# A change to a kernel

A Trainium2 kernel in raw Bass. Each change is traced through the code before it is run; then its result is given, and at the end why.

## The inputs

From the reference program:

~~~python
D_MODEL = 1024
BATCH = 1
SEQ = 256
DEPTH = 1
CHUNK = 64
MEM_LEN = 256
FOX_HEADS = 8
FOX_HEAD_DIM = 64
FOX_WIDTH = FOX_HEADS * FOX_HEAD_DIM
POOL_WIDTH = D_MODEL - FOX_WIDTH
POOL_WINDOWS = (2, 4, 8, 16)
POOL_GROUPS = len(POOL_WINDOWS)
POOL_GROUP_DIM = POOL_WIDTH // POOL_GROUPS
IN_COLS = 3 * FOX_WIDTH + POOL_WIDTH + FOX_HEADS
MEM_HEADS = 4
MEM_HEAD_DIM = 128
MEM_WIDTH = MEM_HEADS * MEM_HEAD_DIM
D_FF = ((-(-8 * D_MODEL // 3) + 255) // 256) * 256
Q_BLOCK = 128
EPS = 1e-6
DEPTH_2 = 2
N_A_LAYERS = DEPTH_2 // 2
N_B_LAYERS = DEPTH_2 - N_A_LAYERS
HEAD_DIM = 64
N_HEADS = D_MODEL // (2 * HEAD_DIM)
D_FF_2 = 2816
CONV_WIDTH = 3
NORM_EPS = 1e-6
_drawn_inputs = setup_inputs
def setup_inputs(seed=0):
    out = dict(first_inputs(seed))
    for name, value in second_inputs(seed + 1).items():
        if name != "x":
            out[name + "_2"] = value
    return out
def setup_inputs(seed=0):
    import zlib
    import numpy as np
    out = dict(_drawn_inputs(seed))
    spreads = {}
    factors = {'g_q_fox': 3.135,
     'g_k_fox': 3.151,
     'g_mem_q': 6.713,
     'g_mem_kv': 4.337,
     'g_q_mem': 6.553,
     'g_k_mem': 6.325,
     'g_ffn': 5.26,
     'kv_norm_g_2': 28.392,
     'attn_subln_g_2': 39.512,
     'norm_g_2': 6.601,
     'attn_lambda_2': 8.0}
    for name, (base, spread) in spreads.items():
        noise = np.random.default_rng([zlib.crc32(name.encode()), seed]).standard_normal(out[name].shape)
        drawn = base * np.exp(spread * noise) if base else spread * noise
        out[name] = __import__('jax').numpy.asarray(drawn.astype(out[name].dtype))
    for name, factor in factors.items():
        out[name] = (out[name] * factor).astype(out[name].dtype)
    return out
~~~

## The kernel

This version passes the check below. Parts that the changes do not touch are left out, as marked.

~~~python
import math
from contextlib import ExitStack
import numpy as np
import concourse.bass as bass
from concourse import mybir
F32 = mybir.dt.float32
F32R = mybir.dt.float32r
ALU = mybir.AluOpType
ACT = mybir.ActivationFunctionType
AX = mybir.AxisListType
P = 128
S = 256
TOKS = S // P
D = 1024
KD = D // P
HALF = 512
FOX_H, FOX_DH = 8, 64
MEM_H, MEM_DH = 4, 128
DIFF_H, DIFF_DH = 8, 64
FF = 2816
FJ = FF // 256
WINDOWS = (2, 4, 8, 16)
EPS = 1e-6
NEG = -1.0e37
RING = 3
UNIT = 2048
U_IN, U_MK, U_OUT, U_MV0, U_MQ, U_MV1, U_MO = 0, 8, 10, 14, 15, 17, 18
U_FFN = (20, 65, 126, 171, 232)
U_CIN, U_COUT = 110, 122
U_K, U_Q0, U_V0, U_Q1, U_V1, U_O = 216, 220, 222, 224, 226, 228
UNITS = 277
SQUARES = 4
GROUPS = SQUARES + 3
FFN_OPS = [("N0a", 0), ("N0b", 0), ("N1a", 0), ("N1b", 0)]
FFN_OPS += [(_n, 0) for _n in ("P1", "P2", "P5", "P6", "P3", "P7")] + [("D0", 0), ("P4", 0), ("D1", 0)]
for _p in range(1, SQUARES):
    FFN_OPS += [("P1", _p), ("P5", _p), ("P6", _p), ("P3", _p), ("P7", _p), ("Da", _p - 1), ("P2", _p), ("P4", _p),
                ("Db", _p - 1)]
# ... lines 39 to 46 stand in the diff
    return 32 * (len(ADDED_T4) * f + ADDED_T4.index(p) + 1)
def down_block(name, p):
    return {"D0": 0, "D1": 1, "Da": 2 * p + 2, "Db": 2 * p + 3, "DN2": FJ - 1}[name]
def is_second(d):
    return d % 2 == 1 and 3 <= d < FJ - 1
def is_product(u):
    return any(u0 <= u < u0 + FFN_UNITS and FFN_OPS[u - u0][0][0] == "P" for u0 in U_FFN)
LOADED = [u for u in range(UNITS) if not is_product(u)]
LOAD = {u: i for i, u in enumerate(LOADED)}
APART = (U_CIN + 1,) + tuple(u + 1 for u in U_FFN)
def home(u):
    return RING if u in APART else u % RING
XT_ORDER = [("x", 8), ("mq", 8), ("ffn0", 8), ("ffn1", 8), ("cin", 8),
            ("cout", 8), ("ffn2", 8), ("ffn3", 8), ("ffn4", 8)]
XT = {}
TD = {}
_x = _t = 0
for _n, _c in XT_ORDER:
    XT[_n], TD[_n] = _x, _t
    if _n == "cout":
        _x += _c
    else:
        _x += TOKS * _c
        _t += TOKS * _c // 2
CHUNKS = dict(XT_ORDER)
ST = {n: i for i, n in enumerate(["h0", "mem", "h1", "h2", "h3", "y0", "h4", "y1", "h5", "y2", "h6", "y3",
                                  "h7", "y4", "h8", "y5"])}
MEAN = {n: 4.0 if n in ("y0", "y2", "y3", "y5") else 1.0 for n in ST}
TOK1 = {n: i + 1 for i, n in enumerate(["ffn1", "cin", "ffn3", "q", "out"])}
H_UP = {n: i for i, n in enumerate(["mq", "ffn0", "ffn1", "cin", "ffn2", "ffn3", "q", "ffn4", "out"])}
def raw_slot(u):
    return LOAD[u] % RING
def h_ready(reader, t, half):
    return 4 * H_UP[reader] + 2 * t + half + 1
G_N2, G_CONV, G_ROWS1 = 0, 96, 120
G_MIX, G_MEMKV, G_MEMQ, G_FFN, G_KV, G_POOL, G_SUB, G_QF, G_KF, G_QM, G_KM = (
    120, 128, 136, 144, 152, 160, 164, 165, 166, 167, 168)
G_ROWS2 = 49
G_ONE = 169
def n2(layer, i):
    return G_N2 + (layer * 6 + i) * KD
def build(nc, a, out):
    lambda_init = 0.8 - 0.6 * math.exp(-0.3)
    SUB_M = 1.0 / (1.0 - lambda_init) ** 2
    slopes = [2.0 ** (-8.0 * (h + 1) / DIFF_H) for h in range(DIFF_H)]
    ctx = ExitStack()
    with ctx:
        def sb(name, shape, dt=F32):
            return ctx.enter_context(nc.sbuf_tensor(name, shape, dt))
        def sem(name):
            return ctx.enter_context(nc.semaphore(name))
        raw = [sb(f"w_raw{s}", [P, UNIT]) for s in range(RING)]
        whi = [sb(f"w_hi{s}", [P, UNIT], F32R) for s in range(RING)]
        wlo = [sb(f"w_lo{s}", [P, UNIT], F32R) for s in range(RING)]
        xhi = sb("xt_hi", [P, KD, S], F32R)
        xlo = sb("xt_lo", [P, KD, S], F32R)
        h = sb("h", [P, TOKS, D])
        nat = sb("nat", [P, TOKS, D])
        Z = sb("Z", [P, TOKS, 4 * HALF])
        QT = sb("QT", [P, 8, S])
        KT = sb("KT", [P, 8, S])
        VD = sb("VD", [P, TOKS, D])
        memKT = VD[:, 0, :].rearrange("p (c t) -> p c t", c=MEM_H)
        memV = VD[:, 1, :].rearrange("p (t c) -> p t c", t=TOKS)
        yhi = sb("mem_T_hi", [P, KD, S], F32R)
        ylo = sb("mem_T_lo", [P, KD, S], F32R)
        whi.append(yhi[:, :, :].rearrange("p k t -> p (k t)"))
        wlo.append(ylo[:, :, :].rearrange("p k t -> p (k t)"))
        ahi = sb("act_hi", [P, 2 * S], F32R)
        alo = sb("act_lo", [P, 2 * S], F32R)
        ahi1 = sb("act1_hi", [P, 2 * S], F32R)
        alo1 = sb("act1_lo", [P, 2 * S], F32R)
        def act_parts(d):
            return (ahi1, alo1) if is_second(d) else (ahi, alo)
        work = sb("work", [P, 4096])
        junk = sb("junk", [P, HALF])
        tmp = sb("tmp", [P, TOKS, HALF])
        gpost = sb("gpost", [P, D])
        gains = sb("gains", [P, 176])
        grow1, grow2 = VD[:, 0, 0:P], VD[:, 0, P:2 * P]
# ... lines 127 to 165 left out
        WB = {"B11": Z[:, 0, :], "B12": Z[:, 1, :], "B21": QT[:, :, :].rearrange("p c t -> p (c t)"),
              "B22": nat[:, :, :].rearrange("p t c -> p (t c)")}
        WT = {"T1": KT[:, :, :].rearrange("p c t -> p (c t)"), "T2": VD[:, :, :].rearrange("p t c -> p (t c)"),
              "T3": WB["B12"]}
        WT["T4"] = WT["T2"]
        OPERAND = {"P1": "B11", "P2": "B21", "P3": "B22", "P4": "T4", "P5": "T1", "P6": "T2", "P7": "T3"}
# ... lines 172 to 213 left out
        t_ok = sem("weight_sums_ready")
# ... lines 215 to 237 left out
        tok1_half = sem("down_sum_tok1_first_half_done")
        def sum_done(reader, u_last, t, half):
            if t == 0:
                return tok0_done, 2 * H_UP[reader] + half + 1
            if half:
                return w_used, u_last + 1
            if reader in TOK1:
                return tok1_half, TOK1[reader]
            return w_used, u_last - 1 if reader == "ffn2" else u_last
        mq_tok0 = sem("memory_queries_tok0_done")
        ev_a, ev_d = sem("group_evacuated_tok0"), sem("group_evacuated_tok1")
        hn_sq, hn_sum, hn_r, hn_x = sem("head_squared"), sem("head_summed"), sem("head_rstd"), sem("head_normed")
        ht, ht_a, ht_d = sem("heads_turned"), sem("heads_T_bank0_out"), sem("heads_T_bank1_out")
        wf_hi_s, wf_lo_s = sem("wf_hi_written"), sem("wf_lo_written")
        f_done, f_raw, f_out = sem("f_product"), sem("f_product_out"), sem("f_logit_out")
        f_act, f_log = sem("f_exp_ln"), sem("f_log_ready")
        c_done, c_out, c_hi = sem("cumsum_done"), sem("cumsum_out"), sem("cumsum_hi_written")
        logf_0, sel_ok = sem("log_f_zeroed"), sem("selectors_ready")
        pt_done, pt_out = sem("pool_turned"), sem("pool_T_out")
        mixed_ok, py_done = sem("pool_mixed"), sem("pool_product")
        mixed16_ok, pads16_ok = sem("widest_window_mixed"), sem("widest_window_pads_zero")
        at_s, at_x, at_e, at_r, at_c, at_v = (sem("scores_done"), sem("row_max_ready"),
                                                    sem("exp_done"), sem("probs_turned"), sem("probs_T_out"),
                                                    sem("values_done"))
        at_o, at_a = sem("attention_out"), sem("diff_probs_ready")
        pads_ok = sem("pool_pads_zero")
        eps_l = sem("eps_sum2_ready")
        kv_t, kv_hi, kv_lo = sem("kv_chunks_turned"), sem("kv_T_hi_written"), sem("kv_T_lo_written")
        q_t, q_hi, q_lo = sem("q_chunks_turned"), sem("q_T_hi_written"), sem("q_T_lo_written")
        ao_t, ao_hi, ao_lo = sem("head_pair_turned"), sem("head_pair_T_hi_written"), sem("head_pair_T_lo_written")
        qz_ok = sem("query_halves_zeroed")
        lam_ok = sem("lambda_ready")
        gate_ok, act_ok, act_t, act_hi, act_lo = (sem("gate_ready"), sem("act_ready"), sem("act_turned"),
                                                  sem("act_hi_written"), sem("act_lo_written"))
        conv_p, conv_t, conv_u, conv_c, conv_x = (sem("conv_product_ready"), sem("conv_turned"), sem("conv_u_out"),
                                                  sem("conv_taps_summed"), sem("conv_x_ready"))
        dve_step, pool_step = sem("dve_step"), sem("pool_step")
        out_done = sem("out_written")
        block = ctx.enter_context(nc.Block())
        M_S, M_X, M_E, M_R = FOX_H, 2 * FOX_H, 2 * FOX_H, FOX_H
        D_S, D_X, D_E, D_R = M_S + MEM_H, M_X + MEM_H, M_E + 2 * MEM_H, M_R + MEM_H
        HT_QF, HT_KF, HT_KM, HT_QM, HT_KD, HT_QD = 0, 1, 2, 3, 4, 6
        FEED_U, FEED_B = (1, 2, 5, 6), (3, 4, 7, 8)
        EV_IN, EV_MEMKV, EV_CIN, EV_K, EV_Q0, EV_V0, EV_Q1, EV_V1 = 0, 4, 6, 12, 14, 15, 16, 17
        EV_P = EV_IN + 3
        SLOTS = ((2, 3), (3, 2), (1, 1), (2, 1), (1, 1), (2, 1), (1, 1), (1, 3))
        HN_D = 5
        FILL_Q, FILL_V = ((3, 3), (3, 4)), ((2, 3), (3, 3), (2, 1), (2, 0))
        @block.sync
        def _(sp):
            def load(u, parts):
                if LOAD[u] >= RING:
                    before = LOADED[LOAD[u] - RING]
                    sp.wait_ge(*((w_lo, before - 1) if before > 1 else (w0_lo, 4 * before + 4)))
                for dst, src in parts:
                    sp.dma_start(dst, src).then_inc(w_loaded[raw_slot(u)], 16)
            def k_unit(u, w, k0, col):
                v = w.rearrange("(k p) f -> p k f", p=P)
                r = raw[raw_slot(u)][:, :].rearrange("p (k c) -> p k c", k=4)
                load(u, [(r[:, i:i + 2, :], v[:, k0 + i:k0 + i + 2, col:col + HALF]) for i in (0, 2)])
            def block_in(name, p, w_gu):
                gu = w_gu.rearrange("(k p) f -> p k f", p=P)
                k0, col = 4 * (name[1] == "2"), 512 + 512 * p + FF * (name[2] == "2")
                r = WB[name].rearrange("p (k c) -> p k c", k=4)
                for i in (0, 2):
                    sp.dma_start(r[:, i:i + 2, :], gu[:, k0 + i:k0 + i + 2, col:col + HALF]).then_inc(b_in[name], 16)
            def ffn(f, w_gu, w_dn, first_blocks=None, next_gu=None):
                u0 = U_FFN[f]
                gu = w_gu.rearrange("(k p) f -> p k f", p=P)
                def up(name):
                    u = u0 + OP[name, 0]
                    j = {"N0": 0, "N1": 1, "N2": FJ - 1}[name[:2]]
                    k0 = 4 * (name[-1] == "b")
                    r = raw[raw_slot(u)][:, :].rearrange("p (k c) -> p k c", k=4)
                    load(u, [(r[:, :, 0:256], gu[:, k0:k0 + 4, j * 256:j * 256 + 256]),
                             (r[:, :, 256:512], gu[:, k0:k0 + 4, j * 256 + FF:j * 256 + FF + 256])])
                def down(name, p=0):
                    u, d = u0 + OP[name, p], down_block(name, p)
                    rows = w_dn[d * 256:d * 256 + 256, :].rearrange("(k p) f -> p k f", p=P)
                    load(u, [(raw[raw_slot(u)][:, D * k:D * k + D], rows[:, k, :]) for k in range(2)])
# ... lines 318 to 325 stand in the diff
                        block_in(name, 0, w_gu)
                up("N0a")
                up("N0b")
                up("N1a")
                if f == 4:
                    for w in first_blocks:
                        sp.wait_ge(*w)
                    first_block("B11")
                up("N1b")
                if f in (0, 2):
                    for w in first_blocks:
                        sp.wait_ge(*w)
                    first_block("B11")
                first_block("B12")
                first_block("B21")
                first_block("B22")
                down("D0")
                down("D1")
                down("Da", 0)
                next_block("B11", "P1", 0)
                next_block("B22", "P3", 0)
                next_block("B21", "P2", 0)
                next_block("B12", "P7", 0)
                down("Db", 0)
                down("Da", 1)
                for p in range(1, SQUARES):
                    next_block("B11", "P1", p)
                    next_block("B22", "P3", p)
                    next_block("B12", "P7", p)
                    if p == 1:
                        down("Db", 1)
                        next_block("B21", "P2", p)
                        down("Da", 2)
                    elif p == 2:
                        down("Db", 2)
                        next_block("B21", "P2", p)
                        up("N2a")
                    else:
                        up("N2b")
                        next_block("B21", "P2", p)
                        down("Da", 3)
                        down("Db", 3)
                        down("DN2")
            def k_groups(u0, w, cols):
                for g, col in enumerate(cols):
                    k_unit(u0 + 2 * g, w, 0, col)
                    k_unit(u0 + 2 * g + 1, w, 4, col)
            w_in = a["w_in"][0].rearrange("(k p) f -> p k f", p=P)
            for n in range(4):
                if n == 0:
                    sp.dma_start(h[:, 0, :], a["x"][0, 0:P, :]).then_inc(in_x[0], 16)
                c = n % 2 * 2 * HALF
                sp.dma_start(raw[n // 2][:, c:c + 2 * HALF].rearrange("p (k c) -> p k c", k=2),
                             w_in[:, 2 * n:2 * n + 2, 0:HALF]).then_inc(in_w0[n], 16)
            sp.dma_start(h[:, 1, :], a["x"][0, P:2 * P, :]).then_inc(in_x[1], 16)
            k_unit(U_IN + 2, a["w_in"][0], 0, 512)
            k_unit(U_IN + 3, a["w_in"][0], 4, 512)
            k_groups(U_IN + 4, a["w_in"][0], (1024, 1536))
            k_groups(U_MK, a["w_mem_kv"][0], (0,))
            for n, (k0, col) in enumerate(((4, 0), (4, 512), (0, 0), (0, 512))):
                k_unit(U_OUT + n, a["w_out"][0], k0, col)
            k_unit(U_MV0, a["w_mem_kv"][0], 0, 512)
            k_groups(U_MQ, a["w_mem_q"][0], (0,))
            k_unit(U_MV1, a["w_mem_kv"][0], 4, 512)
            k_unit(U_MO, a["w_mem_out"][0], 0, 0)
            k_unit(U_MO + 1, a["w_mem_out"][0], 0, 512)
            ffn(0, a["w_gate_up"][0], a["w_down"][0], [(mo_t, 2)], a["ffn_w_gu_2"][0, 0])
            ffn(1, a["ffn_w_gu_2"][0, 0], a["ffn_w_down_2"][0, 0])
            k_groups(U_CIN, a["conv_w_in_2"][0], (0, 1024, 2048, 1536, 2560, 512))
            k_groups(U_COUT, a["conv_w_out_2"][0], (0, 512))
            ffn(2, a["ffn_w_gu_2"][0, 1], a["ffn_w_down_2"][0, 1], [(conv_t, 8), (xt_lo, XT["cout"] + 8)],
                a["ffn_w_gu_2"][1, 0])
            ffn(3, a["ffn_w_gu_2"][1, 0], a["ffn_w_down_2"][1, 0])
            k_groups(U_K, a["w_kv_2"], (0, 512))
            k_groups(U_Q0, a["attn_w_q_2"][0], (0,))
            k_groups(U_V0, a["w_kv_2"], (1024,))
            k_groups(U_Q1, a["attn_w_q_2"][0], (512,))
            k_groups(U_V1, a["w_kv_2"], (1536,))
            for n, (k0, col) in enumerate(((0, 0), (0, 512), (4, 0), (4, 512))):
                k_unit(U_O + n, a["attn_w_o_2"][0], k0, col)
            ffn(4, a["ffn_w_gu_2"][1, 1], a["ffn_w_down_2"][1, 1], [(ao_t, 4)])
            for t in range(TOKS):
                for half in range(2):
                    sp.wait_ge(h_up, h_ready("out", t, half))
                    sp.dma_start(out[0, t * P:t * P + P, half * HALF:half * HALF + HALF],
                                 h[:, t, half * HALF:half * HALF + HALF]).then_inc(out_done, 16)
            sp.wait_ge(out_done, 64)
        @block.gpsimd
        def _(pool):
            steps = [0]
            def link(ins):
                steps[0] += 1
                ins.then_inc(pool_step, 1)
                pool.wait_ge(pool_step, steps[0])
            for o, n in ((G_MEMKV, "g_mem_kv"), (G_MEMQ, "g_mem_q"), (G_FFN, "g_ffn")):
                pool.dma_start(grow2[o - G_ROWS1:o - G_ROWS1 + 8, :],
                               a[n][0].rearrange("(k c) -> k c", c=P)).then_inc(in_gain, 16)
            pool.dma_start(grow2[32:40, :], a["kv_norm_g_2"].rearrange("(k c) -> k c", c=P)).then_inc(in_gain, 16)
            pool.dma_start(grow2[40:44, :], a["pool_scale"][0].rearrange("(k c) -> k c", c=P)).then_inc(in_gain, 16)
            pool.dma_start(grow2[44:45, :], a["attn_subln_g_2"]).then_inc(in_gain, 16)
            for r, n in ((45, "g_q_fox"), (46, "g_k_fox")):
                for c in range(2):
                    pool.dma_start(grow2[r:r + 1, 64 * c:64 * c + 64], a[n]).then_inc(in_gain, 16)
            pool.dma_start(grow2[47:48, :], a["g_q_mem"]).then_inc(in_gain, 16)
            pool.dma_start(grow2[48:49, :], a["g_k_mem"]).then_inc(in_gain, 16)
            pool.dma_start(grow1[0:96, :], a["norm_g_2"].rearrange("l i (k c) -> (l i k) c", c=P)).then_inc(in_gain, 16)
            pool.dma_start(grow1[96:120, :], a["conv_k_2"].rearrange("l w (k c) -> (l w k) c", c=P))\
                .then_inc(in_gain, 16)
            pool.memset(logf[:, :, :], 0.0).then_inc(logf_0, 1)
            pool.memset(mhalf[:, :], -0.5).then_inc(pool_step, 1)
            steps[0] += 1
            pool.wait_ge(pool_step, steps[0])
            with nc.allow_non_contiguous_dma(reason="8 columns of w_in"):
                pool.dma_start(wf[:, :, :], a["w_in"][0].rearrange("(k p) f -> p k f", p=P)[:, :, 2048:2056])\
                    .then_inc(in_small, 16)
            pool.dma_start(bf[:, :], a["b_forget"][0].partition_broadcast(P)).then_inc(in_small, 16)
            pool.dma_start(lamp[:, :, :], a["attn_lambda_2"][0].partition_broadcast(P)).then_inc(in_small, 16)
            for z in (cT, ahi, alo):
                link(pool.memset(z[64:P, :].bitcast(F32), 0.0))
            pool.wait_ge(w_loaded[2], 32)
            for dst, name in ((tri, "c_tri"), (foxmask, "c_mask"), (sel, "c_sel"), (cnt16, "c_cnt")):
                full = (slice(None),) * len(dst.shape)
                pool.dma_start(dst[full], a[name][full]).then_inc(in_const, 16)
            pool.dma_start(wpool[:, :, :], a["w_pool"][0].rearrange("g c d -> c g d")).then_inc(in_wpool, 16)
            def add_block(name, f, p, w_gu):
                n = SQUARES * f + p
                gu = w_gu.rearrange("(k p) f -> p k f", p=P)
                col = 512 + 512 * p + (FF if name == "T3" else 0)
                r = WT[name].rearrange("p (k c) -> p k c", k=4)
                if name == "T3":
                    pool.wait_ge(t_ok, sums_ready(f, p, "T1"))
                else:
                    pool.wait_ge(w_lo, U_FFN[f] + OP["P6", p] - 1)
                for i in (0, 2):
                    pool.dma_start(r[:, i:i + 2, :], gu[:, 4 + i:6 + i, col:col + HALF], accum_op=ALU.add)\
                        .then_inc(t3_in if name == "T3" else t4_in, 16)
            def add_blocks(f, w_gu, p0=0):
                for p in range(p0, SQUARES):
                    add_block("T3", f, p, w_gu)
                    if p in ADDED_T4:
                        add_block("T4", f, p, w_gu)
            def post_gain(b, layer, i):
                pool.wait_ge(*((h_up, 4 * (3 + b - 1) + 4) if b else (py_done, 1)))
                pool.dma_start(gpost[:, :], a["norm_g_2"][layer, i].partition_broadcast(P)).then_inc(post_in, 16)
            def windows():
                pool.wait_ge(pt_out, 2)
                pool.wait_ge(pads_ok, 3)
                for g, w in enumerate(WINDOWS[:3]):
                    src = poolT[g]
                    for level in range(g + 1):
                        d = 1 << level
                        dst = win[level % 2]
                        link(pool.tensor_tensor(dst[:, PAD:PAD + S], src[:, PAD:PAD + S], src[:, PAD - d:PAD + S - d],
                                                ALU.add))
                        src = dst
                    link(pool.tensor_scalar(wmean, src[:, PAD:PAD + S], 1.0 / w, 0.0, ALU.mult, ALU.add))
                    link(pool.tensor_tensor(wmean[:, 0:16], src[:, PAD:PAD + 16], cnt16[:, g, :], ALU.mult))
                    pool.tensor_tensor(mixT[:, g, :], wmean, poolT[g][:, PAD:PAD + S], ALU.subtract)\
                        .then_inc(mixed_ok, 1)
                    pool.wait_ge(mixed_ok, g + 1)
            def rsqrt(dst, var, src, scale, eps, done):
                link(pool.tensor_scalar(var, src, scale, eps, ALU.mult, ALU.add))
                pool.tensor_tensor(dst, var, mhalf[:, 0:dst.shape[1]], ALU.pow).then_inc(done, 1)
            def row_stat(name):
                s = ST[name]
                for t in range(TOKS):
                    pool.wait_ge(ssq, 4 * s + 2 * t + 2)
                    v = SV[:, s, t:t + 1]
                    link(pool.tensor_scalar(v, SS[:, s, t, 0:1], SS[:, s, t, 1:2], MEAN[name] * EPS, ALU.add, ALU.add))
                    pool.tensor_tensor(RS[:, s, t:t + 1], v, mhalf[:, 0:1], ALU.pow).then_inc(rstd, 1)
            def head_stat(n, count, dh, m=1.0):
                pool.wait_ge(hn_sum, n + 1)
                rsqrt(HR[:, n, 0:count], HV[:, n, 0:count], HS[:, n, 0:count], m / dh, m * EPS, hn_r)
            row_stat("h0")
            pool.wait_ge(in_const, 64)
            for g in range(2):
                pool.tensor_copy(selr[g][0:CK], sel[:, 4 * g:4 * g + 4, :]).then_inc(sel_ok, 1)
            head_stat(0, TOKS * FOX_H, FOX_DH)
            head_stat(1, TOKS * FOX_H, FOX_DH)
            pool.wait_ge(ht, 2 * HT_KF + 2)
            pool.memset(pool_rows[:, :, :, 0:PAD], 0.0).then_inc(pads_ok, 1)
            windows()
            row_stat("mem")
            head_stat(2, TOKS * MEM_H, MEM_DH)
            row_stat("h1")
            for t in range(TOKS):
                c = slice(t * MEM_H, t * MEM_H + MEM_H)
                pool.wait_ge(hn_sum, 3 + t + 1)
                link(pool.tensor_scalar(HV[:, 3, c], HS[:, 3, c], 1.0 / MEM_DH, EPS, ALU.mult, ALU.add))
                link(pool.tensor_tensor(HV[:, 3, c], HV[:, 3, c], mhalf[:, 0:MEM_H], ALU.pow))
                pool.tensor_tensor(HR[:, 3, c], HV[:, 3, c], RS[:, ST["h1"], t:t + 1].to_broadcast([P, MEM_H]),
                                   ALU.mult).then_inc(hn_r, 1)
            row_stat("h2")
            post_gain(0, 0, 1)
            pool.dma_start(dist[:, :], a["c_dist"]).then_inc(in_dist, 16)
            add_blocks(0, a["w_gate_up"][0])
            add_block("T3", 1, 0, a["ffn_w_gu_2"][0, 0])
            row_stat("h3")
            add_blocks(1, a["ffn_w_gu_2"][0, 0], 1)
            row_stat("y0")
            post_gain(1, 0, 3)
            row_stat("h4")
            for n, g in enumerate((2, 4)):
                pool.wait_ge(ev_a, EV_CIN + g + 1)
                pool.wait_ge(ev_d, EV_CIN + g + 1)
                pool.tensor_tensor(conv_places[g - 1], conv_places[g - 1], conv_places[g], ALU.mult).then_inc(conv_p, 1)
            row_stat("y1")
            post_gain(2, 0, 5)
            row_stat("h5")
            add_blocks(2, a["ffn_w_gu_2"][0, 1])
            add_block("T3", 3, 0, a["ffn_w_gu_2"][1, 0])
            row_stat("y2")
            post_gain(3, 1, 1)
            row_stat("h6")
            add_blocks(3, a["ffn_w_gu_2"][1, 0], 1)
            row_stat("y3")
            post_gain(4, 1, 3)
            row_stat("h7")
            for p in range(4):
                c = slice(4 * p, 4 * p + 4)
                l0 = lsum[:, 8 * p:8 * p + 8].rearrange("p (h c t) -> p c t h", c=2, t=2)[:, 0]
                pool.wait_ge(at_e, D_E + 8 * (p + 1))
                e = epsl[:, c].rearrange("p (t h) -> p t h", t=2)
                link(pool.tensor_tensor(e, l0, l0, ALU.mult))
# ... lines 550 to 558 left out
        def _(act):
# ... lines 560 to 802 left out
            def ffn(f, stat, reader, gain, k0=0, kv=False):
# ... lines 804 to 808 left out
                def block(name, p):
                    u, n = u0 + OP[name, p], SQUARES * f + p
# ... lines 811 to 813 left out
                    elif src == "T3":
                        act.wait_ge(t3_in, 32 * (n + 1))
                    elif src == "T4" and p in ADDED_T4:
                        act.wait_ge(t4_in, t4_added(f, p))
                    else:
                        act.wait_ge(t_ok, sums_ready(f, p, src))
# ... lines 820 to 828 left out
                def square_gate(p, t):
                    if t == 0:
                        act.wait_ge(act_ok, 2 * GROUPS * f + 2 * (2 + p))
                        act.wait_ge(c_ok, 3 * (SQUARES * f + p) + 3)
# ... lines 833 to 872 left out
                for p in range(1, SQUARES):
# ... lines 874 to 890 left out
                square_gate(SQUARES - 1, 0)
                weights("N2b")
                square_gate(SQUARES - 1, 1)
                weights("Da", SQUARES - 1)
                act_out(2 * SQUARES)
                act_out(2 * SQUARES + 1)
                weights("Db", SQUARES - 1)
# ... lines 898 to 1053 left out
        def _(dve):
# ... lines 1055 to 1066 left out
            def weight_sum(name, f, p):
                n = SQUARES * f + p
                a_name, block_name = {"T1": ("B11", "B12"), "T2": ("T1", "B22"), "T4": ("T2", "B21")}[name]
                dve.wait_ge(b_in[block_name], 32 * (n + 1))
                if name == "T1":
                    dve.wait_ge(b_in["B11"], 32 * (n + 1))
                else:
                    dve.wait_ge(t_ok, sums_ready(f, p, a_name))
                src = WB[a_name] if name == "T1" else WT[a_name]
                dve.tensor_tensor(WT[name], src, WB[block_name], ALU.add).then_inc(t_ok, 1)
# ... lines 1077 to 1369 left out
            weight_sum("T1", 0, 0)
            turned_lo("ffn0", lambda k: G_FFN + k, 1)
            split_at(22)
            def kv_round_lo(r):
                t, k0 = r // 2, 4 * (r % 2)
                dve.wait_ge(kv_hi, r + 1)
                for j in range(4):
                    g, x = G_KV + k0 + j, slice(t * P, t * P + P)
                    ins = dve.scalar_tensor_tensor(out=ylo[:, k0 + j, x], in0=T[1][:, j * P:j * P + P],
                                                   scalar=gains[:, g:g + 1], in1=yhi[:, k0 + j, x].bitcast(F32),
                                                   op0=ALU.mult, op1=ALU.subtract)
                ins.then_inc(kv_lo, 1)
            def x_total(name):
                dve.wait_ge(xt_lo, XT[name] + TOKS * KD)
                steps[0] += 1
                dve.tensor_tensor(xsum, xhi[:, :, :].bitcast(F32), xlo[:, :, :].bitcast(F32), ALU.add).then_inc(dve_step, 1)
                return steps[0]
            def x_sums(total):
                dve.wait_ge(dve_step, total)
                a11, a12 = xsum[:, 0:4, 0:P], xsum[:, 4:8, 0:P]
                a21, a22 = xsum[:, 0:4, P:S], xsum[:, 4:8, P:S]
                link(dve.tensor_tensor(a22, a21, a22, ALU.subtract))
                dve.tensor_tensor(a21, a11, a21, ALU.subtract)
                link(dve.tensor_tensor(a11, a22, a11, ALU.subtract))
                dve.tensor_tensor(a12, a12, a11, ALU.add).then_inc(sx_ok, 1)
            def ffn(f, stat, reader, gain, update=lambda t: None, late_split=None, kv=False):
                u0 = U_FFN[f]
                if f:
                    turned(reader, lambda k: gain + k, u0, update, late_split,
                           (lambda: None) if f % 2 else lambda: weight_sum("T1", f, 0))
                def weights(name, p=0):
                    u = u0 + OP[name, p]
                    lo_of(u, raw[raw_slot(u)][:, :])
                def block(name, p):
                    src = OPERAND[name]
                    lo_of(u0 + OP[name, p], WB[src] if src in WB else WT[src])
                def next_sum(name):
                    if f in (0, 2):
                        weight_sum(name, f + 1, 0)
                def act_of(g, pair, c0=0):
                    for t in range(TOKS):
                        dve.wait_ge(gate_ok, 2 * GROUPS * f + 2 * g + t + 1)
                        dve.scalar_tensor_tensor(out=actn[:, t, c0:c0 + 256], in0=pair[t][:, 256:512],
                                                 scalar=RS[:, ST[stat], t:t + 1], in1=gate[:, t, 0:256],
                                                 op0=ALU.mult, op1=ALU.mult).then_inc(act_ok, 1)
                def result(name, p):
                    m = 3 * (SQUARES * f + p)
                    x, y, z = square_banks(p)
                    dve.wait_ge(w_used, u0 + OP[{"C22": "P7", "C12": "P3", "C11": "P2"}[name], p] + 1)
                    dve.wait_ge(snap, m + 3)
                    if name == "C22":
                        ins = dve.tensor_tensor(p5, p5, x[:, :], ALU.subtract)
                    elif name == "C12":
                        ins = dve.tensor_tensor(q2, z[:, :], q2, ALU.subtract)
                    else:
                        ins = dve.tensor_tensor(q1, y[:, :], q1, ALU.add)
                    ins.then_inc(c_ok, 1)
                def square_act(p, t):
                    dve.wait_ge(gate_ok, 2 * GROUPS * f + 2 * (2 + p) + t + 1)
                    if t == 0:
                        dve.wait_ge(c_ok, 3 * (SQUARES * f + p) + 2)
                    dve.scalar_tensor_tensor(out=actn[:, t, :], in0=p5 if t else q2, scalar=RS[:, ST[stat], t:t + 1],
                                             in1=gate[:, t, :], op0=ALU.mult, op1=ALU.mult).then_inc(act_ok, 1)
                def act_out(d):
                    dve.wait_ge(act_hi, FJ * f + d + 1)
                    hi, lo = act_parts(d)
                    dve.tensor_tensor(lo[:, :], act_bank(d)[:, :], hi[:, :].bitcast(F32), ALU.subtract).then_inc(act_lo, 1)
                total = x_total(reader)
                weights("N1b")
                dve.wait_ge(rstd, 2 * ST[stat] + 2)
                act_of(0, PAIR[0] if f else F0)
                x_sums(total)
                block("P1", 0)
                dve.wait_ge(sx_hi, f + 1)
                dve.tensor_tensor(ylo[:, :, :], xsum, yhi[:, :, :].bitcast(F32), ALU.subtract).then_inc(sx_lo, 1)
                block("P2", 0)
                act_of(1, GU, 256)
                act_out(0)
                if f % 2 == 0:
                    weight_sum("T2", f, 0)
# ... lines 1450 to 1456 stand in the diff
                result("C22", 0)
                weights("D1")
                result("C12", 0)
                weight_sum("T1", f, 1)
                act_out(1)
                result("C11", 0)
                for p in range(1, SQUARES):
                    block("P1", p)
                    weight_sum("T2", f, p)
                    block("P5", p)
# ... lines 1467 to 1474 stand in the diff
                    weights("Da", p - 1)
                    act_out(2 * p + 1)
                    block("P2", p)
                    result("C22", p)
                    block("P4", p)
                    result("C12", p)
                    if p + 1 < SQUARES:
                        weight_sum("T1", f, p + 1)
                    weights("Db", p - 1)
                    result("C11", p)
                weights("N2a")
                square_act(SQUARES - 1, 0)
                weights("N2b")
                square_act(SQUARES - 1, 1)
                next_sum("T1")
                weights("Da", SQUARES - 1)
                next_sum("T2")
                act_out(2 * SQUARES)
                act_out(2 * SQUARES + 1)
                weights("Db", SQUARES - 1)
                act_of(GROUPS - 1, GU)
                if kv:
                    kv_round_lo(0)
                weights("DN2")
                act_out(FJ - 1)
                if kv:
                    kv_round_lo(1)
                split_at(u0 + FFN_UNITS)
                if kv:
                    kv_round_lo(2)
                    kv_round_lo(3)
                split_at(u0 + FFN_UNITS + 1)
            ffn(0, "h2", "ffn0", G_FFN)
            ffn(1, "h3", "ffn1", n2(0, 0), lambda t: h_update("ffn1", U_FFN[0] + FFN_UNITS - 1, t))
            turned("cin", lambda k: n2(0, 2) + k, U_CIN, lambda t: post_update(0, "y0", "cin", t))
            def conv_evac(g):
                evac(EV_CIN + g, U_CIN + 2 * g + 1, conv_places[g][:, 1, :], PAIR[g % 3], "h4")
            def conv_taps(p):
                dve.wait_ge(conv_u, p + 1)
                for w in (1, 0):
                    for k in (2 * p, 2 * p + 1):
                        if w == 0 and k == 2 * p:
                            dve.wait_ge(dve_step, steps[0])
                        g = gains[:, G_CONV + 8 * w + k:G_CONV + 8 * w + k + 1]
                        ins = dve.scalar_tensor_tensor(out=convx[:, k, :], in0=uT[:, k % 4, w:w + S], scalar=g,
                                                       in1=convx[:, k, :], op0=ALU.mult, op1=ALU.add)
                    if w:
                        steps[0] += 1
                        ins.then_inc(dve_step, 1)
                ins.then_inc(conv_c, 1)
            def conv_gate(p):
                dve.wait_ge(conv_t, FEED_B[p])
                dve.wait_ge(conv_c, p + 1)
                x = convx[:, 2 * p:2 * p + 2, :]
                dve.tensor_tensor(x, T[p % 2][:, :].rearrange("p (k t) -> p k t", k=2), x, ALU.mult).then_inc(conv_x, 1)
            def conv_lo(p):
                k = slice(2 * p, 2 * p + 2)
                dve.wait_ge(xt_hi, XT["cout"] + 2 * p + 2)
                dve.tensor_tensor(xlo[:, k, :], convx[:, k, :], xhi[:, k, :].bitcast(F32), ALU.subtract)\
                    .then_inc(xt_lo, 2)
            split_at(U_CIN + 3)
            conv_evac(0)
            for g in (1, 2, 3):
                split_at(U_CIN + 2 * g + 2, U_CIN + 2 * g + 3)
                if g == 1:
                    dve.memset(uT[:, :, 0:2], 0.0).then_inc(pads_ok, 1)
                if g == 3:
                    conv_taps(0)
                conv_evac(g)
            split_at(U_CIN + 10)
            conv_taps(1)
            conv_gate(0)
            split_at(U_CIN + 11)
            conv_gate(1)
            conv_evac(4)
            split_at(U_COUT, U_COUT + 1)
            conv_taps(2)
            conv_lo(0)
            conv_lo(1)
            conv_evac(5)
# ... lines 1555 to 1596 left out
            def combine(i):
                p0, p1 = probs[2 * i % 4], probs[(2 * i + 1) % 4]
# ... lines 1599 to 1603 left out
                for t, c0, c1 in ((0, 0, 128), (1, 128, 384)):
                    dve.scalar_tensor_tensor(out=p0[:, c0:c1], in0=p1[:, c0:c1],
                                             scalar=linv[:, 4 * i + t:4 * i + t + 1], in1=p0[:, c0:c1],
# ... lines 1607 to 1683 left out
        def _(pe):
# ... lines 1685 to 2060 left out
            def ffn(f, reader, waits, kv=False, turned=False, nxt=None):
# ... lines 2062 to 2124 left out
                for p in range(SQUARES):
                    m = 3 * (SQUARES * f + p)
# ... lines 2127 to 2152 left out
                pe.wait_ge(c_ok, 3 * SQUARES * (f + 1))
                up_unit("N2a")
                turn_act(2 * SQUARES, 1 + SQUARES)
                turn_act(2 * SQUARES + 1, 1 + SQUARES, 256)
                up_unit("N2b")
                if kv:
                    pe.wait_ge(act_lo, FJ * f + 2 * SQUARES + 2)
                    kv_round(0)
                down("Da", SQUARES - 1)
# ... lines 2162 to 2164 left out
                down("Db", SQUARES - 1, (lambda: kv_round(2)) if kv else (lambda: None))
# ... lines 2166 to 2426 left out
~~~

## The check

Each version is built for the chip and then run in the instruction-level simulator with its race detector on. The run must end, and the outputs must be finite and agree with the reference within bounds. A version can fail by a data race, a semaphore race, a deadlock, NaN or inf, wrong values, a read of memory that it has not written, or a refusal by the build. The simulator fills memory that was never written with NaN and refuses most reads of bytes that still belong to an earlier tile.

## Change 1, to the kernel above

~~~diff
--- before.py
+++ after.py
@@ -39,8 +39,8 @@
 FFN_OPS += [("N2a", 0), ("N2b", 0), ("Da", SQUARES - 1), ("Db", SQUARES - 1), ("DN2", 0)]
 OP = {name: i for i, name in enumerate(FFN_OPS)}
 FFN_UNITS = len(FFN_OPS)
-SUMS = ((0, "T1"), (0, "T2"), (0, "T4"), (1, "T1"), (1, "T2"), (2, "T1"), (2, "T2"), (3, "T1"), (3, "T2"), (3, "T4"))
-ADDED_T4 = (1, 2)
+SUMS = tuple((_p, _t) for _p in range(SQUARES) for _t in ("T1", "T2"))
+ADDED_T4 = (0, 1, 2, 3)
 def sums_ready(f, p, name):
     return len(SUMS) * f + SUMS.index((p, name)) + 1
 def t4_added(f, p):
@@ -318,8 +318,6 @@
                 def next_block(name, reader, p):
                     if p + 1 < SQUARES or next_gu is not None:
                         sp.wait_ge(w_lo, u0 + OP[reader, p] - 1)
-                        if name == "B21" and p == 0:
-                            sp.wait_ge(t_ok, sums_ready(f, 0, "T4"))
                         block_in(name, (p + 1) % SQUARES, w_gu if p + 1 < SQUARES else next_gu)
                 def first_block(name):
                     if first_blocks:
@@ -1450,7 +1448,6 @@
                 block("P5", 0)
                 block("P6", 0)
                 block("P3", 0)
-                weight_sum("T4", f, 0)
                 block("P7", 0)
                 weights("D0")
                 block("P4", 0)
@@ -1467,8 +1464,6 @@
                     square_act(p - 1, 0)
                     square_act(p - 1, 1)
                     block("P6", p)
-                    if p not in ADDED_T4:
-                        weight_sum("T4", f, p)
                     block("P3", p)
                     block("P7", p)
                     act_out(2 * p)
~~~

### Trace

1. The diff, hunk by hunk.
- Hunk 1: `SUMS` becomes eight entries, (p,"T1"),(p,"T2") for p=0..3. `ADDED_T4` becomes (0,1,2,3). These feed `sums_ready` (semaphore `t_ok`) and `t4_added` (semaphore `t4_in`).
- Hunk 2: the SP queue loses the wait on `t_ok` for T4 before the reload of B21 (buffer QT) at p=0.
- Hunk 3: DVE loses `weight_sum("T4", f, 0)`, which wrote VD and read VD and QT.
- Hunk 4: DVE loses the T4 sum of the other squares outside `ADDED_T4`, formerly p=3.

2. `t_ok` count. For f=0 DVE issues T1(0) before ffn, then T2(0), T1(1), T2(1), T1(2), T2(2), T1(3), T2(3), which is 8 increments. `next_sum` then gives T1(1,0)=9 and T2(1,0)=10. `sums_ready(1,0,"T1")` = 8+0+1 = 9 and `sums_ready(1,0,"T2")` = 10. Odd f skips its own first T1 and T2, so ffn 1 adds 9..16 in all. Ffn 2 starts at 17 through `turned`. The counts agree.

3. Operand content. T4 was T2 + B21. `add_block("T4",...)` reads rows from k=4 at column `512 + 512 * p`, without FF. `block_in("B21",...)` has k0=4 and the same column. T2 and T4 are both VD, so the accumulate gives the same sum. The DMA is issued from GpSimd, and the Trainium skill's DMA page ties accumulate to SWDGE, so it is legal.

4. Does the new T4(0,0) add race with readers of T2? Pool waits `w_lo >= U_FFN[f] + OP["P6", p] - 1`. With `w_lo` counting unit u as u-1 (as `load` does), that is P6's lo part finished, the last read of T2. The two DMAs cover different k halves, so they do not accumulate on the same bytes. ACT's read for P4 waits `t4_in >= t4_added(0,0)` = 32, two DMAs of 16. The next writer of VD, `weight_sum("T2", 0, 1)`, follows `block("P4", 0)` on DVE, whose lo part needs the hi part of the same unit; the body of `lo_of` is left out.

5. Is B21 safe without the removed wait? Its readers were P2's split and the DVE T4 sum. The sum is gone, and `next_block("B21","P2",0)` still waits for P2's `w_lo`. The reload of QT is ordered.

6. Who issues each T4 add? `add_blocks(f, w_gu, p0=0)` runs `for p in range(p0, SQUARES)` and issues T4 if p is in `ADDED_T4`. Calls in Pool order:
- `add_blocks(0, a["w_gate_up"][0])`: T4 for p=0,1,2,3, so `t4_in` reaches 128.
- `add_block("T3", 1, 0, ...)`: T3 only.
- `add_blocks(1, ..., 1)`: p=1,2,3 only.
So T4(1,0) is issued by no printed line. Before the change this was harmless, since p=0 was summed on DVE by the line that hunk 3 removes.

7. Who waits for it? In ACT's `block`, `src == "T4" and p in ADDED_T4` now holds for p=0, giving `act.wait_ge(t4_in, t4_added(f, p))`. For f=1, p=0 the value is 32*(4*1+0+1) = 160. Only 128 has been posted.

8. Could the next add, T4(1,1), supply the missing 32? Pool first waits `t_ok >= sums_ready(1,1,"T1")` = 11 for T3. DVE issues that sum after `block("P4", 0)` and `result("C22", 0)`. Even if T3 passed, T4(1,1) waits for `w_lo` of P6 at p=1. `FFN_OPS` puts ("P4",0), ("D1",0), ("P1",1), ("P5",1), ("P6",1) in that order, and DVE's `block` calls follow it. `w_lo` cannot reach P6(1,1) while ACT stands at P4(1,0) and has not made its hi part. The cycle is ACT on `t4_in` 160, Pool on DVE's progress, DVE on ACT.

9. Other places. Ffn 3 has the same shape: `add_block("T3", 3, 0, ...)` and `add_blocks(3, ..., 1)` leave out T4(3,0). Ffn 4's add calls lie in left-out lines, and nothing is decided there. A left-out `t4_in` increment would have to fit the old totals too; the old counts (64 per ffn from p=1,2) were already met exactly by the printed calls.

10. Does anything fail earlier, in ffn 0? T3(0,0) needs `t_ok` 1, T4(0,0) needs P6(0,0), and P4(0,0) comes after P6 in unit order. All four squares get their adds, with `t4_in` targets 32, 64, 96, 128. Ffn 0 should finish.

11. Weighing. The orderings, counts of `t_ok` and operand contents hold. The missing T4 add for ffn 1, square 0 is certain on every schedule and is met first, with the same omission at ffn 3 later. The forecast is a hang in ffn 1, with ACT waiting for `t4_in` to reach 160 while it stays at 128.

Verdict before the run: it deadlocks (chance of passing: 3 in 100).

### Result

The version deadlocked.

~~~text
DeadlockException: Deadlock detected!
simulate(): machine quiescent with 6 timeline(s) still parked — deadlock:
  Core 0: DVE waits for ACT, ACT waits for PL, PL waits for DVE.
  Core 0: DVE is stuck at I-3771 (TensorTensor, kernel.py:1060): w_hi_written (Sem103) is 74 and must be >= 75. ACT I-1759 (Activation, kernel.py:819) would add 1, but comes 1 instruction after I-1758, where ACT is stuck; 200 more instructions would add to it.
  Core 0: ACT is stuck at I-1758 (EventSemaphore, just before kernel.py:819): block_B21_added_to_T2 (Sem112) is 128 and must be >= 160. PL I-872 (DMACopy, kernel.py:458) would add 16, but comes 2 instructions after I-869, where PL is stuck; 27 more instructions would add to it.
  Core 0: PL is stuck at I-869 (DMACopy, kernel.py:458): weight_sums_ready (Sem110) is 10 and must be >= 11. DVE I-3782 (TensorTensor, kernel.py:1074) would add 1, but comes 7 instructions after I-3771, where DVE is stuck; 29 more instructions would add to it.
  Core 0: SP is stuck at I-256 (DMACopy, kernel.py:293): w_lo_written (Sem104) is 74 and must be >= 76. DVE I-3771 (TensorTensor, kernel.py:1060) would add 1, but DVE is stuck at it; 200 more instructions would add to it.
  Core 0: PE is stuck at I-7262 (EventSemaphore, just before kernel.py:1690): block_results_ready (Sem117) is 12 and must be >= 13. DVE I-3774 (TensorTensor, kernel.py:1419) would add 1, but comes 2 instructions after I-3771, where DVE is stuck; 47 more instructions would add to it.
~~~

## Trying a fix

Step 6 found it: ACT's `block_B21_added_to_T2` (Sem112), 128 against 160, lacks T4(1,0). PL I-872 belongs to a later add. The call must follow `row_stat("h3")`, since DVE awaits that `rstd` before `P1`; step 9's ffn 3 omission needs the same after `row_stat("h6")`.

~~~diff
--- before.py
+++ after.py
@@ -520,4 +520,5 @@
             add_block("T3", 1, 0, a["ffn_w_gu_2"][0, 0])
             row_stat("h3")
+            add_block("T4", 1, 0, a["ffn_w_gu_2"][0, 0])
             add_blocks(1, a["ffn_w_gu_2"][0, 0], 1)
             row_stat("y0")
@@ -536,4 +537,5 @@
             post_gain(3, 1, 1)
             row_stat("h6")
+            add_block("T4", 3, 0, a["ffn_w_gu_2"][1, 0])
             add_blocks(3, a["ffn_w_gu_2"][1, 0], 1)
             row_stat("y3")
~~~

Each new call posts 32, so `t4_in` reaches 160 for ffn 1 and 416 for ffn 3 at square 0. It waits only for `P6` of square 0, which needs nothing later from Pool, and the next T3 add needs a T1 sum made after `P4`. The remaining risk is ffn 4, whose add calls are left out; its first sums are not carried over, so a full `add_blocks` call is likely there. A hidden buffer race is the smaller risk. Chance of passing: 90 in 100.

The patched version passed the check.

The pass confirms that no wait stays short and that the outputs agree; the patched version was not run on a chip. The patch cures the fault by supplying both missing additions and gives up no part of the change. Neither hunk was run alone, so the run does not prove separately that ffn 3 needed its own; the printed calls show that it did. The forecast's "likely" for ffn 4 was a guess at left-out lines.

## Why change 1 failed

The deciding rule is from the code: a wait needs increments issued by instructions that are not blocked behind that wait. Before the change, `weight_sum("T4", f, 0)` on DVE made this operand and ACT waited on `t_ok`, so a Pool loop starting at square 1 was harmless. The hang page of the Trainium skill lists unsatisfiable semaphore waits as a cause of hangs, so a chip would hang too (not run).

The trace in hindsight. Steps 6 to 8 decided it, and they hold. Step 9 named the same omission in ffn 3; the patched version adds the call there as well. Step 4 rested partly on the left-out body of `lo_of`, and step 9 left the ffn 4 calls open. The simulator's pass of the patched version raises no race over the new T4 adds or the removed B21 wait; it settles nothing about the chip.

To carry over. When a change moves an operand's producer to another queue and widens the set of cases that wait for it, list every call that issues the new producer, including prefetched first cases and loops with a start index, and compare the posted total with each wait.
